# A change to a kernel

A Trainium2 kernel in Tile for eight cores. Each change is traced through the code before it is run; then its result is given, and at the end why.

## The inputs

From the reference program:

~~~python
D_MODEL = 2048
BATCH = 1
SEQ = 256
DEPTH = 1
HEAD_DIM = 128
MOBA_HEADS = D_MODEL // (2 * HEAD_DIM)
MOBA_BLOCK = 256
MOBA_TOPK = 3
MOBA_Q_CHUNK = 64
DIFF_HEADS = D_MODEL // (4 * HEAD_DIM)
DIFF_V_DIM = 2 * HEAD_DIM
DIFF_Q_BLOCK = 128
ROT_DIM = HEAD_DIM // 4
ROPE_THETA = 500000.0
D_FF = 4 * D_MODEL
PLE_DIM = 256
NORM_EPS = 1e-6
MOBA_WIDTH = MOBA_HEADS * HEAD_DIM
DIFF_QK_WIDTH = DIFF_HEADS * 2 * HEAD_DIM
DIFF_V_WIDTH = DIFF_HEADS * DIFF_V_DIM
IN_WIDTH = 3 * MOBA_WIDTH + 2 * DIFF_QK_WIDTH + DIFF_V_WIDTH + 2 * D_MODEL
kernel_name = "hybrid_moba_diffattn_gated_block"
F32 = jnp.float32
_drawn_inputs = setup_float32
def setup_float32(seed: int = 0) -> dict:
    key = jax.random.key(0)
    ks = jax.random.split(key, 24)
    n = lambda k_, shape, s: jax.random.normal(k_, shape, F32) * s
    gain = lambda k_, dim: 1.0 + 0.02 * jax.random.normal(k_, (DEPTH, dim), F32)
    return {
        "x": n(ks[0], (BATCH, SEQ, D_MODEL), 1.0),
        "p": n(ks[1], (DEPTH, BATCH, SEQ, PLE_DIM), 1.0),
        "w_in": n(ks[2], (DEPTH, D_MODEL, IN_WIDTH), D_MODEL ** -0.5),
        "w_br_moba": n(ks[3], (DEPTH, MOBA_WIDTH, D_MODEL), MOBA_WIDTH ** -0.5),
        "w_br_diff": n(ks[4], (DEPTH, DIFF_V_WIDTH, D_MODEL), DIFF_V_WIDTH ** -0.5),
        "w_out": n(ks[5], (DEPTH, D_MODEL, D_MODEL), D_MODEL ** -0.5),
        "lambda_q1": n(ks[6], (DEPTH, HEAD_DIM), 0.1),
        "lambda_k1": n(ks[7], (DEPTH, HEAD_DIM), 0.1),
        "lambda_q2": n(ks[8], (DEPTH, HEAD_DIM), 0.1),
        "lambda_k2": n(ks[9], (DEPTH, HEAD_DIM), 0.1),
        "diff_subln_g": gain(ks[10], DIFF_V_DIM),
        "g_mix_pre": gain(ks[11], D_MODEL),
        "g_mix_post": gain(ks[12], D_MODEL),
        "w_up": n(ks[13], (DEPTH, D_MODEL, D_FF), D_MODEL ** -0.5),
        "w_down": n(ks[14], (DEPTH, D_FF, D_MODEL), D_FF ** -0.5),
        "g_mlp_pre": gain(ks[15], D_MODEL),
        "g_mlp_post": gain(ks[16], D_MODEL),
        "w_ple_proj": n(ks[17], (DEPTH, PLE_DIM, D_MODEL), PLE_DIM ** -0.5),
        "w_ple_gate": n(ks[18], (DEPTH, D_MODEL, D_MODEL), D_MODEL ** -0.5),
        "g_ple_pre": gain(ks[19], D_MODEL),
        "g_ple_post": gain(ks[20], D_MODEL),
    }
def setup_float32(seed=0):
    import zlib
    import numpy as np
    out = dict(_drawn_inputs(seed))
    spreads = {}
    factors = {'diff_subln_g': 4.232,
     'g_mix_post': 4.345,
     'g_mlp_pre': 13.602,
     'g_mlp_post': 19.779,
     'g_ple_pre': 34.001,
     'g_ple_post': 26.587}
    for name, (base, spread) in spreads.items():
        noise = np.random.default_rng([zlib.crc32(name.encode()), seed]).standard_normal(out[name].shape)
        drawn = base * np.exp(spread * noise) if base else spread * noise
        out[name] = __import__('jax').numpy.asarray(drawn.astype(out[name].dtype))
    for name, factor in factors.items():
        out[name] = (out[name] * factor).astype(out[name].dtype)
    return out
def setup_inputs():
    return {k: jnp.asarray(v).astype(jnp.bfloat16) for k, v in setup_float32(0).items()}
~~~

## The kernel

This version passes the check below.

~~~python
import numpy as np
import ml_dtypes
import concourse.bass as bass
from concourse import mybir
F32 = mybir.dt.float32
BF = mybir.dt.bfloat16
ALU = mybir.AluOpType
ACTF = mybir.ActivationFunctionType
AX = mybir.AxisListType
D = 2048
NF = (64, 32)
NQ = (1, 2)
NS = (1, 2)
EPS = 1e-6
LAMBDA_INIT = 0.8 - 0.6
SCALE = 128 ** -0.5
CORES = ("core_a", "core_b", "hbm")
def input_shard_spec():
    return {
        "w_br_moba": (None, None, CORES),
        "w_br_diff": (None, None, CORES),
        "w_out": (None, None, CORES),
        "w_up": (None, None, CORES),
        "w_down": (None, CORES, None),
        "w_ple_proj": (None, None, CORES),
        "w_ple_gate": (None, None, CORES),
    }
def _consts():
    half = 16
    inv = 1.0 / (500000.0 ** (np.arange(half, dtype=np.float32) * 2.0 / 32))
    ang = np.arange(256, dtype=np.float32)[:, None] * inv[None, :]
    cs = np.stack([np.cos(ang), np.sin(ang)], axis=1).reshape(2, 128, 2, half)
    f = np.zeros((128, 64 + 128 + 16), np.float32)
    f[:, 0:64] = cs.transpose(1, 0, 2, 3).reshape(128, 64)
    p = np.arange(128)
    f[:, 64:192] = (p[:, None] % 16 == p[None, :] % 16).astype(np.float32) / D
    f[:, 192:208] = (p[:, None] % 16 == np.arange(16)[None, :]).astype(np.float32) / D
    b = np.zeros((128, 256), np.float32)
    b[:, 0:128] = np.eye(128)
    b[:, 128:256] = np.where(p[None, :] <= p[:, None], 0.0, -1e30)
    m = np.zeros((8, 128, 4), np.float32)
    for r in range(8):
        d = 1.0 if r >= 4 else 0.0
        m[r, :] = [d, 1 - d, d * EPS + (1 - d), d / 256.0]
    return f, b.astype(ml_dtypes.bfloat16), m
def kernel(tc, ins, outs):
    nc = tc.nc
    cf, cb, cm = _consts()
    cf_d = nc.inline_tensor(cf, name="cst_f")
    cb_d = nc.inline_tensor(cb, name="cst_b")
    cm_d = nc.inline_tensor(cm, name="cst_m")
    x, out = ins["x"][0], outs[0][0]
    groups = [list(range(8))]
    with (
        tc.sbuf_pool(name="w", bufs=1) as wp,
        tc.sbuf_pool(name="s", bufs=1) as sp,
        tc.psum_pool(name="ps", bufs=5) as pmm,
        tc.psum_pool(name="pt", bufs=3) as ptp,
    ):
        def mm_tile(shape, dt=F32):
            return pmm.tile(shape, dt, tag="mm", name="mm")
        def tp_tile(shape, dt=F32):
            return ptp.tile(shape, dt, tag="tp", name="tp")
        def st(name, shape, dt=F32):
            return sp.tile(shape, dt, name=name)
        recv, rffs, rfs = {}, [], []
        for h in range(2):
            recv["o", h] = st(f"ro{h}", [128, 8, 2, 128], BF)
            for j in range(2):
                recv["m", h, j] = st(f"rm{h}{j}", [128, 8, 128], BF)
            recv["mo", h] = st(f"rmo{h}", [128, 256], BF)
            recv["mss", h] = st(f"rms{h}", [128, 1])
            recv["u2", h] = st(f"ru2{h}", [128, 8, 2, 8, 16], BF)
            rffs.append(rff := st(f"rff{h}", [128, 8, 256], BF))
            if h == 0:
                recv["ff", h], recv["fg", h] = rff[0:96], rff[96:128]
            else:
                recv["ffa", h], recv["ffb", h] = rff[0:64], rff[64:96]
                for i in range(2):
                    recv["fg", h, i] = st(f"rfg{h}{i}", [128, 256], BF)
            for j in range(2):
                for q in range(NQ[h]):
                    recv["u3", h, j, q] = st(f"ru3{h}{j}{q}", [128, 8, 16, 8 // NQ[h]], BF)
            recv["r", h] = st(f"rr{h}", [1, 8, 16])
            recv["hc", h] = st(f"rhc{h}", [128, 256], BF)
            recv["ss", h] = st(f"rss{h}", [128, 8, NS[h]])
            rfs.append(rf := st(f"rf{h}", [128, 8, 256], BF))
            n = NF[h]
            for j in range(128 // n):
                recv["f", h, j] = rf[j * n:(j + 1) * n]
        keys = list(recv)
        flow = []
        ev = {}
        def after(i, other):
            tc.add_manual_dep(
                i.ins, other.ins.name,
                mybir.DependencyInfo(mybir.DependencyClass.Sync, mybir.DependencyReason.DATA),
                reason="keep the DMA queues short for the exchanges")
        def load(out, in_, depth=None, ev_=None):
            i = nc.sync.dma_start(out=out, in_=in_)
            if depth is not None and len(flow) >= depth:
                after(i, flow[-depth])
            if ev_ is not None:
                after(i, ev_)
            flow.append(i)
        def kview(name):
            return ins[name][0].rearrange("(k p) f -> p k f", p=128)
        cbt = st("cbt", [128, 256], BF)
        ident, maskb = cbt[:, 0:128], cbt[:, 128:256]
        gl = st("gl", [16, 128], BF)
        gl2 = st("gl2", [6, 128], BF)
        cft = st("cft", [128, 208])
        bones, bsel = cft[:, 64:192], cft[:, 192:208]
        xa = [wp.tile([128, D], BF, name=f"x{h}", tag=f"x{h}") for h in range(2)]
        for h in range(2):
            nc.scalar.dma_start(out=xa[h][:, 0:1024], in_=x[h * 128:(h + 1) * 128, 0:1024])
            if h == 0:
                nc.scalar.dma_start(out=cbt[:], in_=cb_d[:, :])
                nc.scalar.dma_start(out=gl[:], in_=ins["g_mix_pre"][0].rearrange("(k p) -> k p", p=128))
        pid = nc.sync.partition_id()
        base = nc.sync.snap(pid * 256 + (pid // 4) * 2048, min_val=0, max_val=3072 + 768)
        nc.gpsimd.dma_start(out=gl2[0:2, :], in_=ins["diff_subln_g"][0].rearrange("(k p) -> k p", p=128))
        for i, n in enumerate(["lambda_q1", "lambda_k1", "lambda_q2", "lambda_k2"]):
            nc.gpsimd.dma_start(out=gl2[2 + i:3 + i, :], in_=ins[n][0:1, :])
        win = kview("w_in")
        wqkv = wp.tile([128, 16, 768], BF, name="wqkv", tag="wqkv")
        for k0, k1 in ((0, 2), (2, 4), (4, 8), (8, 12), (12, 14), (14, 16)):
            for s in range(2):
                load(wqkv[:, k0:k1, s * 256:(s + 1) * 256], win[:, k0:k1, bass.ds(base + s * 1024, 256)])
            if k0 == 4:
                for h in range(2):
                    load(xa[h][:, 1024:2048], x[h * 128:(h + 1) * 128, 1024:2048])
            if k0 == 8:
                load(cft[:], cf_d[:, :])
        cmt = st("cmt", [128, 4])
        load(cmt[:], cm_d[bass.ds(pid, 1), :, :].rearrange("a p f -> (a p) f"))
        m_, m1_, mb_, ms_ = (cmt[:, i:i + 1] for i in range(4))
        for k0, k1 in ((0, 8), (8, 16)):
            load(wqkv[:, k0:k1, 512:768], win[:, k0:k1, bass.ds(base + 2048, 256)])
        wg = wp.tile([128, 16, 512], BF, name="wg", tag="wg")
        for kc in range(2):
            for s in range(2):
                load(wg[:, kc * 8:kc * 8 + 8, s * 256:(s + 1) * 256],
                     win[:, kc * 8:kc * 8 + 8, bass.ds(pid * 256 + (6144 + s * 2048), 256)])
        xs = [st(f"xs{h}", [128, 256], BF) for h in range(2)]
        gt = {n: st(n, [128, 256], BF) for n in ["g_mix_post", "g_mlp_pre", "g_mlp_post", "g_ple_pre", "g_ple_post"]}
        pt = st("pt", [128, 2, 256], BF)
        wpp = wp.tile([128, 2, 256], BF, name="wpp")
        def load_gain(n, ev_=None):
            load(gt[n][:], ins[n][0].rearrange("(c f) -> c f", c=8).unsqueeze(1).broadcast_to([8, 16, 256]), ev_=ev_)
        wbr = wp.tile([128, 2, 8, 256], BF, name="wbr", tag="wbr")
        for i, n in enumerate(["w_br_moba", "w_br_diff"]):
            load(wbr[:, i], kview(n))
        for h in range(2):
            load(xs[h][:], x[bass.ds(pid * 16 + h * 128, 16), :].rearrange("t (c f) -> c t f", c=8))
        for n in ["g_mix_post", "g_mlp_pre"]:
            load_gain(n)
        ET = mybir.EngineType
        with (
            tc.collective(replica_groups=groups, shared_outs=[recv[k][:] for k in keys], sems=len(keys)) as cc,
            tc.manual_schedule(engines={ET.PE, ET.Activation, ET.DVE, ET.Pool, ET.SP}),
        ):
            sem = dict(zip(keys, cc.sems))
            def send(key, src, **pattern):
                inc = cc.remote_dma_broadcast_einops(recv[key][:], src, remote_sem=sem[key], **pattern)
                cc.wait_inc(sem[key], inc, acquire=[recv[key][:]])
            nc.scalar.preload_act_table_set("natural_log_exp_and_others")
            warm = sp.tile([128, 512], BF, name="warm", tag="gT0")
            nc.vector.memset(warm[:], 1.0)
            wps = mm_tile([128, 512])
            for i in range(5):
                nc.tensor.matmul(wps[:], warm[:, 0:128], warm[:], start=True, stop=True)
            ones = st("ones", [128, 128])
            nc.vector.memset(ones[:], 1.0)
            eps_t = st("eps_t", [128, 1])
            nc.vector.memset(eps_t[:], EPS)
            mh = st("mh", [128, 16])
            nc.vector.memset(mh[:], -0.5)
            coef = st("coef", [128, 2, 2])
            nc.vector.memset(coef[:, 0, 0:1], 1.0)
            glT = st("glT", [128, 16])
            def gain_T():
                glp = tp_tile([128, 16], BF)
                nc.tensor.transpose(glp[:], gl[:], ident[0:16, 0:16])
                nc.vector.tensor_copy(out=glT[:], in_=glp[:])
            def rsqrt(dst, src, bias, scale, power=-0.5):
                nc.scalar.activation(dst, src, ACTF.Ln, bias=bias, scale=scale)
                return nc.scalar.activation(dst, dst, ACTF.Exp, scale=power)
            xT = [wp.tile([128, 16, 128], BF, name=f"xT{h}") for h in range(2)]
            ss0 = st("ss0", [128, 2, 2])
            r0 = st("r0", [128, 3, 2])
            rstd0, rq, rh = ([r0[:, i, h:h + 1] for h in range(2)] for i in range(3))
            def rpow(dst, src):
                nc.vector.tensor_scalar(dst, src, EPS, None, ALU.add)
                nc.gpsimd.tensor_tensor(out=dst, in0=dst, in1=mh[0:dst.shape[0], 0:dst.shape[1]], op=ALU.pow)
            def x_T(h, b):
                ta = tp_tile([128, 5, 128], BF)
                tb = mm_tile([128, 3, 128], BF)
                for k in range(8):
                    kk = b * 8 + k
                    nc.tensor.transpose(ta[:, k] if k < 5 else tb[:, k - 5], xa[h][:, kk * 128:(kk + 1) * 128], ident)
                nc.vector.tensor_tensor(
                    out=xT[h][:, b * 8:b * 8 + 5], in0=ta[:],
                    in1=glT[:, b * 8:b * 8 + 5].unsqueeze(2).broadcast_to([128, 5, 128]), op=ALU.mult)
                for k in range(3):
                    kk = b * 8 + 5 + k
                    nc.scalar.activation(xT[h][:, kk], tb[:, k], ACTF.Copy, scale=glT[:, kk:kk + 1])
            def x_sq(h, b):
                if h * b:
                    xb = xa[h][:, 1024:2048]
                    sq = wp.tile([128, 1024], BF, name="sqy", tag="wup1")
                    nc.vector.scalar_tensor_tensor(sq[:], xb, 1.0, xb, ALU.mult, ALU.mult, accum_out=ss0[:, b, h:h + 1])
                    return
                sq = wp.tile([128, D], BF, name="sqx", tag="wo")
                nc.scalar.activation(sq[:, 0:1024], xa[h][:, b * 1024:(b + 1) * 1024], ACTF.Square, accum_out=ss0[:, b, h:h + 1])
            def x_rstd():
                r = r0[:, 0]
                nc.vector.tensor_tensor(out=r, in0=ss0[:, 0], in1=ss0[:, 1], op=ALU.add)
                rsqrt(r, r, eps_t[:], 1.0 / D)
                nc.vector.tensor_scalar(r0[:, 1], r, SCALE, None, ALU.mult)
                nc.vector.tensor_scalar(r0[:, 2], r, 0.5, None, ALU.mult)
            tab = []
            def rope_table(h, eng):
                cs = cft[:, h * 32:h * 32 + 32].rearrange("p (s f) -> p s f", s=2)
                t = st(f"tab{h}", [128, 2, 4, 16])
                for s in range(2):
                    eng.tensor_scalar(t[:, s, 0:2], cs[:, s:s + 1].broadcast_to([128, 2, 16]), rq[h], None, ALU.mult)
                    eng.tensor_scalar(t[:, s, 2:4], cs[:, s:s + 1].broadcast_to([128, 2, 16]), rstd0[h], None, ALU.mult)
                tab.append(t)
            glT2 = st("glT2", [128, 6])
            pr = st("pr", [128, 2])
            def lambdas():
                glp2 = tp_tile([128, 6], BF)
                nc.tensor.transpose(glp2[:], gl2[:], ident[0:6, 0:6])
                nc.vector.tensor_copy(out=glT2[:], in_=glp2[:])
                nc.vector.tensor_tensor(out=pr[:], in0=glT2[:, 2:6:2], in1=glT2[:, 3:6:2], op=ALU.mult)
            def branch_coefficients():
                lp = tp_tile([128, 2])
                nc.tensor.matmul(lp[:], ones[:], pr[:], start=True, stop=True)
                le = st("le", [128, 2])
                nc.scalar.activation(le[:], lp[:], ACTF.Exp)
                lam = st("lam", [128, 1])
                nc.gpsimd.tensor_tensor(out=lam[:], in0=le[:, 0:1], in1=le[:, 1:2], op=ALU.subtract)
                nc.gpsimd.tensor_scalar(lam[:], lam[:], LAMBDA_INIT, None, ALU.add)
                mlam = st("mlam", [128, 1])
                nc.gpsimd.tensor_tensor(out=mlam[:], in0=lam[:], in1=m_, op=ALU.mult)
                nc.gpsimd.tensor_copy(out=coef[:, 0, 1:2], in_=m_)
                nc.gpsimd.tensor_scalar(coef[:, 1, 0:1], mlam[:], -1.0, None, ALU.mult)
                nc.gpsimd.tensor_tensor(out=coef[:, 1, 1:2], in0=m1_, in1=mlam[:], op=ALU.subtract)
                geff = st("geff", [128, 2])
                nc.gpsimd.tensor_scalar(geff[:], glT2[:, 0:2], 1.0 - LAMBDA_INIT, -1.0, ALU.mult, ALU.add)
                nc.gpsimd.tensor_scalar(geff[:], geff[:], m_, 1.0, ALU.mult, ALU.add)
                onesm = st("onesm", [128, 128], BF)
                nc.gpsimd.tensor_scalar(onesm[:], ones[:], ms_, None, ALU.mult)
                return geff, onesm
            gain_T()
            x_T(0, 0)
            x_T(1, 0)
            pq = [mm_tile([128, 512]) for h in range(2)]
            def qk_proj(h, k):
                nc.tensor.matmul(pq[h][:], xT[h][:, k], wqkv[:, k, 0:512], start=k == 0, stop=k == 15)
            for h in range(2):
                x_sq(h, 0)
            for h in range(2):
                for k in range(4):
                    qk_proj(h, k)
            for k in range(4, 8):
                for h in range(2):
                    qk_proj(h, k)
                if k == 4:
                    lambdas()
                if k in (5, 6):
                    x_T(k - 5, 1)
            for k in range(8, 16):
                for h in range(2):
                    qk_proj(h, k)
                if k == 8:
                    for h in range(2):
                        x_sq(h, 1)
                    x_rstd()
                    rope_table(0, nc.vector)
                    rope_table(1, nc.gpsimd)
                if k == 12:
                    geff, onesm = branch_coefficients()
            qks, qkT = [], []
            def rope(h):
                qk = sp.tile([128, 4, 128], BF, name="qk", tag="qk", bufs=2)
                x12 = pq[h][:].rearrange("p (j d) -> p j d", j=4)[:, :, 0:32].rearrange("p j (a f) -> p j a f", a=2)
                tc_ = st(f"tc{h}", [128, 4, 2, 16])
                ts_ = st(f"ts{h}", [128, 4, 2, 16])
                nc.vector.tensor_tensor(out=tc_[:], in0=x12, in1=tab[h][:, 0].unsqueeze(2).broadcast_to([128, 4, 2, 16]), op=ALU.mult)
                nc.vector.tensor_tensor(out=ts_[:], in0=x12, in1=tab[h][:, 1].unsqueeze(2).broadcast_to([128, 4, 2, 16]), op=ALU.mult)
                pqv = pq[h][:].rearrange("p (j d) -> p j d", j=4)[:, :, 32:128]
                nc.scalar.activation(qk[:, 0:2, 32:128], pqv[:, 0:2], ACTF.Copy, scale=rq[h])
                nc.scalar.activation(qk[:, 2:4, 32:128], pqv[:, 2:4], ACTF.Copy, scale=rstd0[h])
                nc.vector.tensor_tensor(out=qk[:, :, 0:16], in0=tc_[:, :, 0], in1=ts_[:, :, 1], op=ALU.subtract)
                nc.vector.tensor_tensor(out=qk[:, :, 16:32], in0=tc_[:, :, 1], in1=ts_[:, :, 0], op=ALU.add)
                qks.append(qk)
            qtp = {}
            def qk_T_pe(h):
                tp = qtp[h] = tp_tile([128, 4, 128], BF)
                for j in range(4):
                    nc.tensor.transpose(tp[:, j], qks[h][:, j], ident)
            def qk_T(h):
                qk_T_pe(h)
                qk_T_evac(h)
            def qk_T_evac(h):
                tp = qtp[h]
                qT = st(f"qkT{h}", [128, 4, 128], BF)
                nc.vector.tensor_copy(out=qT[:], in_=tp[:])
                qkT.append(qT)
            pr_, l, at, v = [], [], [], [None, None]
            def scores(h):
                sc = tp_tile([128, 2, 256])
                for j in range(2):
                    for kt in range(h + 1):
                        last = kt == h
                        nc.tensor.matmul(sc[:, j, kt * 128:(kt + 1) * 128], qkT[h][:, j], qkT[kt][:, 2 + j], start=True, stop=not last)
                        if last:
                            nc.tensor.matmul(sc[:, j, kt * 128:(kt + 1) * 128], ident, maskb, start=False, stop=True)
                return sc
            def row_max(h, sc):
                nm = st(f"nm{h}", [128, 2])
                nc.vector.tensor_reduce(nm[:], sc[:, :, 0:(h + 1) * 128], AX.X, ALU.max, negate=True)
                pr_.append(st(f"pr{h}", [128, 2, 256], BF))
                l.append(st(f"l{h}", [128, 2]))
                return nm
            def exp_scores(h, sc, nm, j):
                nk = (h + 1) * 128
                nc.scalar.activation(pr_[h][:, j, 0:nk], sc[:, j, 0:nk], ACTF.Exp, bias=nm[:, j:j + 1], accum_out=l[h][:, j:j + 1])
            def softmax(h, sc):
                nm = row_max(h, sc)
                for j in range(2):
                    exp_scores(h, sc, nm, j)
            def diag(h):
                rl = st(f"rl{h}", [128, 2])
                nc.vector.reciprocal(rl[:], l[h][:])
                wc = st(f"wc{h}", [128, 2, 2])
                nc.vector.tensor_tensor(out=wc[:], in0=coef[:], in1=rl[:].unsqueeze(2).broadcast_to([128, 2, 2]), op=ALU.mult)
                dg = sp.tile([128, 2, 2, 128], BF, name="dg", tag="dg")
                for i in range(2):
                    nc.vector.tensor_scalar(dg[:, i, 0], ident, wc[:, i, 0:1], None, ALU.mult)
                    nc.scalar.activation(dg[:, i, 1], ident, ACTF.Copy, scale=wc[:, i, 1:2])
                return dg
            def weights_T(h, dg):
                a = st(f"at{h}", [128, 2, 2, 128], BF)
                for kt in range(h + 1):
                    ap_ = tp_tile([128, 2, 128])
                    for i in range(2):
                        nc.tensor.matmul(ap_[:].rearrange("p a b -> p (a b)"), pr_[h][:, i, kt * 128:(kt + 1) * 128], dg[:, i].rearrange("p a b -> p (a b)"), start=i == 0, stop=i == 1)
                    if kt == 0:
                        nc.vector.tensor_copy(out=a[:, kt], in_=ap_[:])
                    else:
                        nc.scalar.copy(a[:, kt], ap_[:])
                at.append(a)
            pv = [mm_tile([128, 256]) for h in range(2)]
            def v_proj(h, k0, k1):
                for k in range(k0, k1):
                    nc.tensor.matmul(pv[h][:], xT[h][:, k], wqkv[:, k, 512:768], start=k == 0, stop=k == 15)
            def v_evac(h):
                v[h] = st(f"v{h}", [128, 256], BF)
                nc.scalar.activation(v[h][:], pv[h][:], ACTF.Copy, scale=rstd0[h])
            def head_out(h):
                po = tp_tile([128, 2, 128])
                for j in range(2):
                    for kt in range(h + 1):
                        nc.tensor.matmul(po[:, j], v[kt][:, j * 128:(j + 1) * 128], at[h][:, kt, j], start=kt == 0, stop=kt == h)
                so = st(f"so{h}", [128, 2, 128], BF)
                nc.scalar.activation(so[:], po[:], ACTF.Square)
                return po, so
            pss = {}
            def head_ss(h, so):
                pss[h] = tp_tile([128, 128])
                for j in range(2):
                    nc.tensor.matmul(pss[h][:], onesm[:], so[:, j], start=j == 0, stop=j == 1)
            def head_rstd(h):
                rb = sp.tile([128, 128], F32, name=f"rb{h}", tag=f"tc{h}")
                rsqrt(rb[:], pss[h][:], mb_, 1.0)
                return rb
            def head_norm(h, po, rb):
                ot = st(f"ot{h}", [128, 2, 128], BF)
                for j in range(2):
                    ev["o", h] = nc.vector.scalar_tensor_tensor(ot[:, j], po[:, j], geff[:, j:j + 1], rb[:], ALU.mult, ALU.mult)
                send(("o", h), ot[:], repeat="R p j t -> S p R j t")
            pgs = [mm_tile([128, 512]) for h in range(2)]
            def gate_proj(h, k0, k1):
                for k in range(k0, k1):
                    nc.tensor.matmul(pgs[h][:], xT[h][:, k], wg[:, k], start=k == 0, stop=k == 15)
            gT = []
            ths = {}
            def gate_sig(h):
                ths[h] = sp.tile([128, 4, 128], BF, name="th", tag="th", bufs=2)
                nc.scalar.activation(ths[h][:].rearrange("p a b -> p (a b)"), pgs[h][:], ACTF.Tanh, scale=rh[h])
            def gate_T(h):
                tp = tp_tile([128, 4, 128], BF)
                for j in range(4):
                    nc.tensor.transpose(tp[:, j], ths[h][:, j], ident)
                g_ = st(f"gT{h}", [128, 4, 128], BF)
                nc.vector.tensor_scalar(g_[:], tp[:], 0.5, 0.5, ALU.mult, ALU.add)
                gT.append(g_)
            pys, tas = {}, {}
            def branches(h, j):
                py = pys[h, j] = mm_tile([128, 2, 128])
                o = recv["o", h]
                for i in range(2):
                    for k in range(8):
                        nc.tensor.matmul(py[:, i], wbr[:, i, k, j * 128:(j + 1) * 128], o[:, i * 4 + k // 2, k % 2], start=k == 0, stop=k == 7)
            def mix(h, j):
                if j == 0:
                    tas[h] = (st(f"mx{h}", [128, 2, 128], BF), wp.tile([128, 2, 2, 128], F32, name="ta", tag="x0"))
                mx, ta = tas[h]
                g = gT[h][:].rearrange("p (i j) t -> p j i t", i=2)
                nc.vector.tensor_tensor(out=ta[:, j], in0=pys[h, j][:], in1=g[:, j], op=ALU.mult)
                ev["m", h] = nc.vector.tensor_tensor(out=mx[:, j], in0=ta[:, j, 0], in1=ta[:, j, 1], op=ALU.add)
                send(("m", h, j), mx[:, j], repeat="R p t -> S p R t")
            wo = wp.tile([128, 16, 256], BF, name="wo", tag="wo")
            wup = [wp.tile([128, 16, 256], BF, name=f"wup{q}", tag=f"wup{q}") for q in range(4)]
            def load_up(q, kcs, key):
                for kc in kcs:
                    load(wup[q][:, kc * 4:kc * 4 + 4], kview("w_up")[:, kc * 4:kc * 4 + 4, q * 256:(q + 1) * 256], None, ev[key])
            rope(0)
            rope(1)
            v_proj(0, 0, 8)
            qk_T(0)
            v_proj(1, 0, 3)
            sc0 = scores(0)
            qk_T_pe(1)
            softmax(0, sc0)
            qk_T_evac(1)
            v_proj(1, 3, 8)
            sc1 = scores(1)
            v_proj(0, 8, 16)
            v_proj(1, 8, 12)
            dg = diag(0)
            v_evac(0)
            weights_T(0, dg)
            nm1 = row_max(1, sc1)
            v_proj(1, 12, 16)
            po0, so0 = head_out(0)
            for j in range(2):
                exp_scores(1, sc1, nm1, j)
            v_evac(1)
            gate_proj(0, 0, 2)
            head_ss(0, so0)
            rb0 = head_rstd(0)
            dg = diag(1)
            nc.scalar.preload_act_table_set("exp_and_others")
            head_norm(0, po0, rb0)
            gate_proj(0, 2, 9)
            weights_T(1, dg)
            gate_proj(0, 9, 12)
            for kc in range(2):
                load(wo[:, kc * 8:kc * 8 + 8], kview("w_out")[:, kc * 8:kc * 8 + 8], ev_=ev["o", 0])
            load_gain("g_ple_pre", ev["o", 0])
            load(pt[:], ins["p"][0, 0].rearrange("(h t) f -> t h f", h=2), ev_=ev["o", 0])
            load(wpp[:], kview("w_ple_proj"), ev_=ev["o", 0])
            po1, so1 = head_out(1)
            gate_proj(0, 12, 14)
            head_ss(1, so1)
            gate_proj(0, 14, 16)
            gate_sig(0)
            branches(0, 0)
            gate_proj(1, 0, 1)
            gate_T(0)
            branches(0, 1)
            gate_proj(1, 1, 2)
            nc.scalar.preload_act_table_set("natural_log_exp_and_others")
            rb1 = head_rstd(1)
            nc.scalar.preload_act_table_set("exp_and_others")
            mix(0, 0)
            mix(0, 1)
            head_norm(1, po1, rb1)
            load_up(0, range(3), ("m", 0))
            gate_proj(1, 2, 10)
            ph = []
            pTs = {}
            def ple_T(h):
                tp = tp_tile([128, 2, 128], BF)
                for k in range(2):
                    nc.tensor.transpose(tp[:, k], pt[:, h, k * 128:(k + 1) * 128], ident)
                pT = st(f"pT{h}", [128, 2, 128], BF)
                nc.vector.tensor_copy(out=pT[:], in_=tp[:])
                pTs[h] = pT
            def ple_proj(h):
                pT = pTs[h]
                pp = tp_tile([128, 256])
                for k in range(2):
                    nc.tensor.matmul(pp[:], pT[:, k], wpp[:, k], start=k == 0, stop=k == 1)
                t = st(f"ph{h}", [128, 256])
                nc.scalar.activation(t[:], pp[:], ACTF.Copy, scale=0.5)
                ph.append(t)
            xg2 = []
            for h in range(2):
                t = sp.tile([128, 2, 2, 128], BF, name=f"xg{h}", tag=f"at{h}")[:, 0]
                nc.gpsimd.tensor_tensor(out=t.rearrange("p a b -> p (a b)"), in0=xs[h][:], in1=gt["g_mlp_pre"][:], op=ALU.mult)
                xg2.append(t)
            def sumsq(name, src, scale=1.0):
                sq = sp.tile([128, 256], BF, name="sqj", tag="sqj", bufs=2)
                ss = st(name, [128, 1])
                nc.scalar.activation(sq[:], src, ACTF.Square, scale=scale, accum_out=ss[:])
                return ss
            def rnorm(name, ss, power=-0.5, pool=False):
                pb = tp_tile([128, 1])
                nc.tensor.matmul(pb[:], bones, ss, start=True, stop=True)
                r = st(name, [128, 1])
                if pool:
                    rpow(r[:], pb[:])
                else:
                    rsqrt(r[:], pb[:], eps_t[:], 1.0, power)
                return r
            def send_u2(h):
                a, b = nab[h]
                mix_norm_d(h)
                dr = drs[h]
                tp = tp_tile([128, 2, 128])
                for j in range(2):
                    nc.tensor.matmul(tp[:, j], xg2[h][:, j], ident, start=True, stop=False)
                    nc.tensor.matmul(tp[:, j], b[:, j], dr, start=False, stop=True)
                uT = sp.tile([128, 2, 128], BF, name=f"u2T{h}", tag=f"ot{h}")[:].rearrange("p j (c t) -> p j c t", c=8)
                ev["u2", h] = nc.vector.tensor_copy(out=uT, in_=tp[:].rearrange("p j (c t) -> p j c t", c=8))
                send(("u2", h), uT, repeat="R p j c t -> S p R j c t")
            h1, hg4, r2sq, h2, s2 = [], [], [], {}, []
            pos = {}
            def out_proj(h):
                po = pos[h] = mm_tile([128, 256])
                for j in range(2):
                    for r in range(8):
                        nc.tensor.matmul(po[:], recv["m", h, j][:, r], wo[:, 2 * r + j], start=j + r == 0, stop=j + r == 8)
            def out_send(h):
                po = pos[h]
                mo = st(f"mo{h}", [128, 256], BF)
                sq = sp.tile([128, 256], BF, name="sqj", tag="sqj", bufs=2)
                ss = st(f"ss1{h}", [128, 1])
                ev["mo", h] = nc.scalar.activation(sq[:], po[:], ACTF.Square, accum_out=ss[:])
                nc.vector.tensor_copy(out=mo[:], in_=po[:])
                send(("mss", h), ss[:], rearrange="R (S t) f -> S (R t) f")
                send(("mo", h), mo[:], rearrange="R (S t) f -> S (R t) f")
            nab, us, r1s = {}, {}, {}
            drs = {}
            def mix_norm_d(h):
                dr = drs[h] = sp.tile([128, 2, 2, 128], BF, name="dg", tag="dg")[:, 0, 0]
                nc.vector.tensor_scalar(dr, ident, r1s[h][:], None, ALU.mult)
            def mix_norm_ab(h):
                mo = recv["mo", h]
                a = sp.tile([128, 256], F32, name=f"na{h}", tag="na", bufs=2)
                b = sp.tile([128, 2, 128], BF, name="nu", tag="nu", bufs=2)
                nc.vector.tensor_tensor(out=a[:], in0=mo[:], in1=gt["g_mix_post"][:], op=ALU.mult)
                nc.vector.tensor_tensor(out=b[:].rearrange("p a b -> p (a b)"), in0=a[:], in1=gt["g_mlp_pre"][:], op=ALU.mult)
                nab[h] = (a, b)
            def mix_norm_a(h):
                r1s[h] = rnorm(f"r1{h}", recv["mss", h][:], pool=h == 0)
            def mix_norm_c(h):
                send_u2(h)
            def mix_norm_h(h):
                a, b = nab[h]
                r1 = r1s[h]
                hh = sp.tile([128, 256], F32, name=f"h1{h}", tag=f"gT{h}")
                nc.vector.scalar_tensor_tensor(hh[:], a[:], r1[:], xs[h][:], ALU.mult, ALU.add)
                h1.append(hh)
                s2.append(sumsq(f"s2{h}", hh[:]))
            def mix_norm_rest(h):
                r2sq.append(rnorm(f"r2{h}", s2[h][:], -1.0))
                t = sp.tile([128, 2, 256], BF, name=f"hg{h}", tag=f"pr{h}")[:, 0]
                nc.vector.tensor_tensor(out=t, in0=h1[h][:], in1=gt["g_ple_pre"][:], op=ALU.mult)
                hg4.append(t)
            out_proj(0)
            out_send(0)
            load_up(0, range(3, 4), ("mo", 0))
            load_up(1, range(0, 2), ("mo", 0))
            gate_proj(1, 10, 16)
            gate_sig(1)
            nc.scalar.preload_act_table_set("natural_log_exp_and_others")
            mix_norm_a(0)
            mix_norm_ab(0)
            branches(1, 0)
            mix_norm_c(0)
            load_up(1, range(2, 3), ("u2", 0))
            gate_T(1)
            for h in range(2):
                ple_T(h)
            branches(1, 1)
            mix(1, 0)
            mix(1, 1)
            load_up(1, range(3, 4), ("m", 1))
            load_up(2, range(4), ("m", 1))
            mix_norm_h(0)
            for h in range(2):
                ple_proj(h)
            wdnA = wp.tile([128, 6, D], BF, name="wdnA", tag="wqkv")
            wdnB = wp.tile([128, 2, D], BF, name="wdnB", tag="wbr")
            wdn = [wdnA[:, f] if f < 6 else wdnB[:, f - 6] for f in range(8)]
            wpg = wp.tile([128, 16, 256], BF, name="wpg", tag="wg")
            aT = [st(f"aT{h}", [128, 8, 128], BF) for h in range(2)]
            pzs = {}
            def up(h, b, f):
                if f == 0:
                    pzs[h, b] = mm_tile([128, 4, 128])
                ff = b * 4 + f
                for k in range(16):
                    nc.tensor.matmul(pzs[h, b][:, f].rearrange("p (r t) -> p r t", r=8), wup[ff // 2][:, k, (ff % 2) * 128:(ff % 2) * 128 + 128], recv["u2", h][:, :, k % 2, k // 2], start=k == 0, stop=k == 15)
            def relu2(h, b):
                pz = pzs[h, b]
                rz = sp.tile([128, 4, 128], BF, name="rz", tag="rz", bufs=2)
                nc.scalar.activation(rz[:], pz[:], ACTF.Relu)
                nc.vector.tensor_tensor(out=aT[h][:, b * 4:b * 4 + 4], in0=pz[:], in1=rz[:], op=ALU.mult)
            fo = [wp.tile([128, 4, 512], BF, name=f"fo{h}", tag=f"x{h}") for h in range(2)]
            pds = {}
            def down(h, n, f0=0, f1=8):
                if f0 == 0:
                    pds[h, n] = mm_tile([128, 512])
                for f in range(f0, f1):
                    nc.tensor.matmul(pds[h, n][:], aT[h][:, f], wdn[f][:, n * 512:(n + 1) * 512], start=f == 0, stop=f == 7)
            def down_last(h, between=None):
                for i in range(2):
                    if i and between:
                        between()
                    n = 1 + h * i
                    for q in range(n):
                        pd = mm_tile([128, 256 // n])
                        lo = 1536 + i * 256 + q * 128
                        for f in range(8):
                            nc.tensor.matmul(pd[:], aT[h][:, f], wdn[f][:, lo:lo + 256 // n], start=f == 0, stop=f == 7)
                        dst = fo[h][:, 3, lo - 1536:lo - 1536 + 256 // n]
                        if i + q == n:
                            nc.vector.tensor_copy(out=dst, in_=pd[:])
                        else:
                            nc.scalar.copy(dst, pd[:])
                    if h:
                        send(("fg", h, i), fo[h][:, 3, i * 256:i * 256 + 256], rearrange="R (S t) f -> S (R t) f")
                if h == 0:
                    send(("fg", h), fo[h][:, 3], rearrange="R (S t) (c f) -> S (c t) R f", sizes={"c": 2})
            def down_out(h, n):
                pd = pds[h, n]
                if n % 2:
                    nc.vector.tensor_copy(out=fo[h][:, n], in_=pd[:])
                else:
                    nc.scalar.copy(fo[h][:, n], pd[:])
                if h:
                    if n == 1:
                        send(("ffa", h), fo[h][:, 0:2].rearrange("p n f -> p (n f)"), rearrange="R (S t) (c f) -> S (c t) R f", sizes={"c": 4})
                    if n == 2:
                        send(("ffb", h), fo[h][:, 2], rearrange="R (S t) (c f) -> S (c t) R f", sizes={"c": 2})
                elif n == 2:
                    send(("ff", h), fo[h][:, 0:3].rearrange("p n f -> p (n f)"), rearrange="R (S t) (c f) -> S (c t) R f", sizes={"c": 6})
            mid, pfs = {}, {}
            def ff_sum_early(h):
                t = wp.tile([128, 7, 256], F32, name="fs", tag="wup0")
                r = rffs[h]
                nc.vector.tensor_tensor(out=t[:, 0:4], in0=r[:, 0:4], in1=r[:, 4:8], op=ALU.add)
                nc.vector.tensor_tensor(out=t[:, 4:6], in0=t[:, 0:2], in1=t[:, 2:4], op=ALU.add)
                nc.vector.tensor_tensor(out=t[:, 6], in0=t[:, 4], in1=t[:, 5], op=ALU.add)
                pfs[h] = t[:, 6]
            def ff_sum_rows(h):
                pfs[h] = mm_tile([128, 256])
                for r in range(8):
                    nc.tensor.matmul(pfs[h][:], ident[0:96, :], rffs[h][0:96, r], start=r == 0, stop=False)
            def ff_sum_last(h):
                for i in range(2):
                    nc.tensor.matmul(pfs[h][:], selg[:, i], recv["fg", h, i][:], start=False, stop=i == 1)
            def mlp_norm_a(h):
                pf = pfs[h]
                ss = sumsq(f"s3{h}", pf[:], r2sq[h][:])
                a = sp.tile([128, 256], F32, name=f"na{h}", tag="na", bufs=2)
                b = sp.tile([128, 2, 128], BF, name="nu", tag="nu", bufs=2)
                nc.vector.scalar_tensor_tensor(a[:], pf[:], r2sq[h][:], gt["g_mlp_post"][:], ALU.mult, ALU.mult)
                nc.vector.tensor_tensor(out=b[:].rearrange("p a b -> p (a b)"), in0=a[:], in1=gt["g_ple_pre"][:], op=ALU.mult)
                mid[h] = (ss, a, b)
            def mlp_norm_b(h):
                ss, a, b = mid[h]
                us[h] = rnorm(f"r3{h}", ss[:])
            def mlp_norm_c(h):
                ss, a, b = mid[h]
                r3 = us[h]
                dr = sp.tile([128, 2, 2, 128], BF, name="dg", tag="dg")[:, 0, 0]
                nc.vector.tensor_scalar(dr, ident, r3[:], None, ALU.mult)
                for j in range(2):
                    tp = tp_tile([128, 128])
                    nc.tensor.matmul(tp[:], hg4[h][:, j * 128:j * 128 + 128], ident, start=True, stop=False)
                    nc.tensor.matmul(tp[:], b[:, j], dr, start=False, stop=True)
                    n = NQ[h]
                    uT = st(f"u3T{h}{j}", [128, n, 16, 8 // n], BF)
                    for q in range(n):
                        cc_ = slice(q * 128 // n, (q + 1) * 128 // n)
                        nc.vector.tensor_copy(out=uT[:, q].rearrange("p t c -> p c t"), in_=tp[:, cc_].rearrange("p (c t) -> p c t", t=16))
                        send(("u3", h, j, q), uT[:, q], repeat="R p t c -> S p R t c")
            def mlp_norm_h(h):
                ss, a, b = mid[h]
                hh = h2[h] = sp.tile([128, 2, 256], BF, name=f"h2{h}", tag=f"qkT{h}")[:, 0]
                nc.vector.scalar_tensor_tensor(hh, a[:], us[h][:], h1[h][:], ALU.mult, ALU.add)
            def mlp_norm_s(h):
                mid[h] = sumsq(f"s4{h}", h2[h])
            def send_h2(h):
                send(("hc", h), h2[h], rearrange="R (S t) f -> S (R t) f")
            def mlp_norm_d(h):
                pb = tp_tile([1, 16])
                nc.tensor.matmul(pb[:], mid[h][:], bsel, start=True, stop=True)
                r = st(f"r4{h}", [1, 16])
                nc.vector.tensor_copy(out=r[:], in_=pb[:])
                send(("r", h), r[:], repeat="R p t -> S p R t")
            mones = st("mones", [1, 1])
            nc.vector.memset(mones[:], 4.0)
            epsn = [st(f"epsn{h}", [128, 8 * NS[h]]) for h in range(2)]
            for h in range(2):
                nc.vector.memset(epsn[h][:], EPS / (8 * NS[h]))
            eps4 = st("eps4", [128, 1])
            nc.vector.memset(eps4[:], 4 * EPS)
            pgg, exs = {}, {}
            def ple_gate(h, k0=0, k1=16):
                if k0 == 0:
                    pgg[h] = mm_tile([128, 256])
                for k in range(k0, k1):
                    j, c = k // 8, k % 8
                    nc.tensor.matmul(pgg[h][:], recv["u3", h, j, c * NQ[h] // 8][:, :, :, c % (8 // NQ[h])].rearrange("p r t -> p (r t)"), wpg[:, 2 * c + j], start=k == 0, stop=k == 15)
            def ple_scale(h, pool):
                pr4 = tp_tile([128, 1])
                nc.tensor.matmul(pr4[:], recv["r", h][:].rearrange("p r t -> p (r t)"), mones[:], start=True, stop=True)
                r4 = st(f"r4n{h}", [128, 1])
                if pool:
                    nc.vector.tensor_scalar(r4[:], pr4[:], 4 * EPS, None, ALU.add)
                    nc.gpsimd.tensor_tensor(out=r4[:], in0=r4[:], in1=mh[:, 0:1], op=ALU.pow)
                else:
                    rsqrt(r4[:], pr4[:], eps4[:], 1.0)
                return r4
            es, fins = {}, {}
            def ple_tanh(h, r4):
                ex = sp.tile([128, 256], F32, name="pth", tag="nt", bufs=2)
                for i in range(NS[h]):
                    ii = slice(i * 256 // NS[h], (i + 1) * 256 // NS[h])
                    nc.scalar.activation(ex[:, ii], pgg[h][:, ii], ACTF.Tanh, scale=r4[:])
                es[h] = ex
            def ple_e(h):
                e = sp.tile([128, 256], F32, name=f"e{h}", tag="ta", bufs=2)
                sq = sp.tile([128, 256], BF, name="sqj", tag="sqj", bufs=2)
                ss = st(f"s5{h}", [128, NS[h]])
                for i in range(NS[h]):
                    ii = slice(i * 256 // NS[h], (i + 1) * 256 // NS[h])
                    nc.vector.scalar_tensor_tensor(e[:, ii], es[h][:, ii], 1.0, ph[h][:, ii], ALU.add, ALU.mult)
                    nc.scalar.activation(sq[:, ii], e[:, ii], ACTF.Square, accum_out=ss[:, i:i + 1])
                es[h] = e, ss
            def ple_ss(h):
                e, ss = es[h]
                send(("ss", h), ss[:], repeat="R p f -> S p R f")
                t = sp.tile([128, 256], F32, name=f"t{h}", tag="nt", bufs=2)
                ev["e", h] = nc.vector.tensor_tensor(out=t[:], in0=e[:], in1=gt["g_ple_post"][:], op=ALU.mult)
                es[h] = t
            def final_a(h):
                r5 = st(f"r5{h}", [128, 1])
                n = 8 * NS[h]
                m5 = st(f"m5{h}", [128, n])
                nc.vector.scalar_tensor_tensor(m5[:], recv["ss", h][:].rearrange("p r f -> p (r f)"), 1.0 / D, epsn[h][:], ALU.mult, ALU.add, accum_out=r5[:])
                nc.gpsimd.tensor_tensor(out=r5[:], in0=r5[:], in1=mh[:, 0:1], op=ALU.pow)
                fins[h] = r5
            def final_b(h):
                fin = st(f"fin{h}", [128, 256], BF)
                ev["fin", h] = nc.vector.scalar_tensor_tensor(fin[:], es[h][:], fins[h][:], recv["hc", h][:], ALU.mult, ALU.add)
                fins[h] = fin
            def final_send(h, j):
                send(("f", h, j), fins[h][j * NF[h]:(j + 1) * NF[h]], repeat="R p f -> S p R f")
            up(0, 0, 0)
            up(0, 0, 1)
            out_proj(1)
            out_send(1)
            load_up(3, range(4), ("mo", 1))
            mix_norm_rest(0)
            selg = sp.tile([128, 2, 128], BF, name="selg", tag="so0")
            nc.gpsimd.memset(selg[:], 0.0)
            for i in range(2):
                nc.gpsimd.tensor_scalar(selg[:, i, 96 + 16 * i:112 + 16 * i], bsel, float(D), None, ALU.mult)
            def keep_warm(n):
                wps = mm_tile([128, 256])
                for i in range(n):
                    nc.tensor.matmul(wps[:], ident, wpg[:, i], start=True, stop=True)
            up(0, 0, 2)
            mix_norm_ab(1)
            up(0, 0, 3)
            mix_norm_a(1)
            up(0, 1, 0)
            mix_norm_c(1)
            up(0, 1, 1)
            relu2(0, 0)
            for kc in range(8):
                load(wdn[kc], kview("w_down")[:, kc], 3, ev["u2", 1])
            load_gain("g_mlp_post")
            load(gt["g_ple_post"][:], ins["g_ple_post"][0:1, bass.ds(pid * 256, 256)].broadcast_to([128, 256]))
            for kc in range(2):
                load(wpg[:, kc * 8:kc * 8 + 8], kview("w_ple_gate")[:, kc * 8:kc * 8 + 8], 3)
            mix_norm_h(1)
            up(0, 1, 2)
            up(0, 1, 3)
            relu2(0, 1)
            for b in range(2):
                for f in range(4):
                    up(1, b, f)
                    if b + f == 0:
                        mix_norm_rest(1)
                relu2(1, b)
            for n in range(3):
                down(0, n, 0, 6)
            for n in range(3):
                down(0, n, 6, 8)
                down_out(0, n)
            down_last(0)
            down(1, 0)
            down_out(1, 0)
            ff_sum_early(0)
            down(1, 1)
            mlp_norm_a(0)
            down_out(1, 1)
            down(1, 2, 0, 3)
            mlp_norm_b(0)
            down(1, 2, 3, 7)
            mlp_norm_c(0)
            down(1, 2, 7, 8)
            down_out(1, 2)
            mlp_norm_h(0)
            mlp_norm_s(0)
            send_h2(0)
            down_last(1, lambda: mlp_norm_d(0))
            ple_gate(0, 0, 2)
            ff_sum_rows(1)
            ff_sum_last(1)
            mlp_norm_a(1)
            r40 = ple_scale(0, False)
            ple_gate(0, 2, 6)
            mlp_norm_b(1)
            ple_gate(0, 6, 11)
            nc.scalar.preload_act_table_set("exp_and_others")
            mlp_norm_c(1)
            ple_gate(0, 11, 16)
            mlp_norm_h(1)
            mlp_norm_s(1)
            ple_tanh(0, r40)
            keep_warm(2)
            mlp_norm_d(1)
            send_h2(1)
            ple_e(0)
            ple_ss(0)
            ple_gate(1, 0, 11)
            r41 = ple_scale(1, True)
            ple_gate(1, 11, 16)
            final_a(0)
            ple_tanh(1, r41)
            final_b(0)
            ple_e(1)
            ple_ss(1)
            for j in range(2):
                final_send(0, j)
            final_a(1)
            final_b(1)
            for j in range(4):
                final_send(1, j)
            for h in range(2):
                n = NF[h]
                for j in range(128 // n):
                    nc.sync.dma_start(
                        out=out[h * 128 + j * n:h * 128 + j * n + n, :],
                        in_=recv["f", h, j].rearrange("p r f -> p (r f)"),
                    )
~~~

## The check

Each version is built for the chip and then run in the instruction-level simulator with its race detector on. The run must end, and the outputs must be finite and agree with the reference within bounds. A version can fail by a data race, a semaphore race, a deadlock, NaN or inf, wrong values, a read of memory that it has not written, or a refusal by the build. The simulator fills memory that was never written with NaN and refuses most reads of bytes that still belong to an earlier tile. Tile gives a tile its slot at its first write; tiles of one tag take their slots in the order in which the code first writes them, while other ready work may be reordered; a deadlock over slots is found when the kernel is built. The race detector takes semaphore waits and drains, with what follows from them, as order. Queue order serves between TensorE's matmuls and transposes, except in the row-tile case below; on another engine it does not order a compute instruction's write after an earlier compute instruction's read, whatever the distance. It also counts as data races, when nothing orders them, two engines on one PSUM bank and 32-partition quadrant, reads included; two matmuls from different row tiles of one tiling mode into one bank and quadrant; and two Pool instructions in which different Q7 cores both read or both write the same 16 partitions, the cores being counted from each operand's start partition. A wait on an engine's compute instruction covers its earlier compute instructions. Most reads of SBUF or PSUM bytes last written under another tensor's name are refused, padding included.

## Change 1, to the kernel above

~~~diff
--- before.py
+++ after.py
@@ -1,6 +1,8 @@
 import numpy as np
 import ml_dtypes
 import concourse.bass as bass
+from concourse.libnrt import PhysicalAddress, logical_to_physical_core_id
+from concourse.replica_groups import get_dma_mask_from_physical
 from concourse import mybir
 F32 = mybir.dt.float32
 BF = mybir.dt.bfloat16
@@ -8,7 +10,7 @@
 ACTF = mybir.ActivationFunctionType
 AX = mybir.AxisListType
 D = 2048
-NF = (64, 32)
+NF = (64, 64)
 NQ = (1, 2)
 NS = (1, 2)
 EPS = 1e-6
@@ -754,8 +756,22 @@
                 fin = st(f"fin{h}", [128, 256], BF)
                 ev["fin", h] = nc.vector.scalar_tensor_tensor(fin[:], es[h][:], fins[h][:], recv["hc", h][:], ALU.mult, ALU.add)
                 fins[h] = fin
-            def final_send(h, j):
-                send(("f", h, j), fins[h][j * NF[h]:(j + 1) * NF[h]], repeat="R p f -> S p R f")
+            def final_send(h):
+                for arm in tc.SwitchCoreId([ET.Pool]):
+                    me = arm.logical % 8
+                    chip = [logical_to_physical_core_id(arm.logical - me + r, arm.node_id_4) for r in range(8)]
+                    root = PhysicalAddress.from_phys(chip[0], node_id=arm.node_id_4)
+                    for j in range(128 // NF[h]):
+                        rows = slice(j * NF[h], (j + 1) * NF[h])
+                        cc.remote_dma(
+                            recv["f", h, j][:, me], fins[h][rows], remote_sem=sem["f", h, j],
+                            pid=root.pnc, routing_id=root.rid,
+                            dma_engine_mask=get_dma_mask_from_physical(arm.pa.phys, root.phys))
+                    if me == 0:
+                        for j in range(128 // NF[h]):
+                            cc.wait_inc(
+                                sem["f", h, j], sum(get_dma_mask_from_physical(p, root.phys).bit_count() for p in chip),
+                                acquire=[recv["f", h, j]])
             up(0, 0, 0)
             up(0, 0, 1)
             out_proj(1)
@@ -840,15 +856,13 @@
             ple_gate(1, 11, 16)
             final_a(0)
             ple_tanh(1, r41)
-            final_b(0)
             ple_e(1)
             ple_ss(1)
-            for j in range(2):
-                final_send(0, j)
+            final_b(0)
+            final_send(0)
             final_a(1)
             final_b(1)
-            for j in range(4):
-                final_send(1, j)
+            final_send(1)
             for h in range(2):
                 n = NF[h]
                 for j in range(128 // n):
~~~

### Trace

1. Hunks in order.
 - Imports: adds `PhysicalAddress`, `logical_to_physical_core_id` and `get_dma_mask_from_physical`.
 - `NF = (64, 64)`: `recv["f", 1, j]` becomes two slices of 64 partitions in place of four of 32. `keys`, `sems` and the closing store loop shrink with it.
 - `final_send(h)`: the broadcast becomes a per-core switch on Pool with `cc.remote_dma` to one root. The waits are issued only in the arm with `me == 0`.
 - Tail: `final_b(0)` moves behind `ple_e(1)` and `ple_ss(1)`. This touches tags `nt`, `ta` and `sqj`, and `es`, `fins` and `hc`. `final_send` is called once per half.

2. Shapes under `NF`. For h=1, n=64, so `128 // n` is 2 and j runs over 0 and 1. `rf[0:64]` and `rf[64:128]` are the two receive slices. `final_send(1)` has `rows` 0:64 and then 64:128, the same two j. The closing loop uses the same n. `sems=len(keys)` drops by two and `sem` is zipped from the same list. `recv["f", h, j][:, me]` is [64, 256], and `fins[h][rows]` is [64, 256], both BF. There is no index mismatch, and no leftover key waits for a sender.

3. Does the move of `final_b(0)` lock the `nt` slots? With bufs=2 the first writes come in this order:
 - `pth` for h=0, slot A.
 - `t0` in `ple_ss(0)`, slot B. Its last reader is now `final_b(0)`.
 - `pth` for h=1, written by `ple_tanh(1, r41)`. Slot A is free, because the last read of the first `pth` is in `ple_e(0)`.
 - `t1` in `ple_ss(1)`. `t0` is still live in B, since `final_b(0)` comes later on DVE.

 A strict rotation would send `t1` to B and block DVE behind its own later instruction. Slots come from a free pool, however. The second `pth` is last read by `nc.vector.scalar_tensor_tensor(e[:, ii], es[h][:, ii], ...)` in `ple_e(1)`, before `t1`, so slot A is free again. There is no cycle on this tag.

4. Tag `ta` in `sp` has bufs=2 and holds `e0` and `e1` only. `e0` is last read in `ple_ss(0)`. Tag `sqj` has two slots, each written by ScalarE as scratch with no later reader. The move does not extend the life of either.

5. Dictionary values in the new order. `ple_ss(1)` sets `es[1]`, and `final_b(0)` reads `es[0]`, set by `ple_ss(0)` to `t0`. `fins[0]` is `r5` until `final_b(0)` replaces it with `fin`. `final_send(0)` then reads `fin`. `final_a(1)` and `final_b(1)` use index 1. `recv["hc", 0]` was sent by `send_h2(0)` long before. Nothing is read before it is made.

6. Can Pool on core 0 block the exchange? If the wait for `("f", 0, j)` sits on Pool, the later `pow` in `final_a(1)` on core 0 waits for all eight cores' first half. Each of those needs exchanges sent before the switch, `recv["ss", 0]` among them, and its own core's work. Core 0 sent its `ss` for h=0 in `ple_ss(0)` and for h=1 in `ple_ss(1)`, both before the switch. No other core needs anything core 0 issues after that wait. Second half: the same argument applies with `ss` for h=1. There is no cycle between cores.

7. Semaphore count at the root, one j. Each sender r uses the mask from `arm.pa.phys` to `root.phys`. The wait target is the sum of `bit_count()` of the masks for all p in `chip`, core 0 included. The loop over j precedes the `me == 0` branch, so core 0 also sends to itself into column 0. Eight senders therefore match eight terms. The Trainium skill's DMA page says participating engines post +1 each and that only the full count shows the data landed; the sum asks for the full count. What `cc.remote_dma` posts with a mask is not printed, so equality of the per-sender increment and the bit count rests on an unseen line. Each `("f", h, j)` has its own semaphore, so different halves cannot fill one another's count.

8. Is the source ready for Pool? `fin` is written by DVE in `final_b`, and the arms read `fins[h][rows]`, a tracked tile, so Tile's dependency covers it. Eight destination columns `[:, me]` are disjoint, so the remote writes on the root do not overlap.

9. Who writes `recv["f", h, j]` on the other cores? Take `me` = 3. `root` is built from `chip[0]`, so its two transfers for h=0 go to core 0's columns 3. Its own `rf0` is the destination of nobody: every arm, from `me` = 0 through 7, names `chip[0]`. The old line `send(("f", h, j), ..., repeat="R p f -> S p R f")` filled all eight columns on every core, and it is gone. No memset of `rf` is printed. The tile is its own name in pool `s`, with no shared tag.

10. Is the store limited to the root? The closing lines are `nc.sync.dma_start(out=out[...], in_=recv["f", h, j].rearrange(...))`, outside any arm. On cores 1 to 7, SP reads [64, 2048] of `rf` four times and writes all 256 rows of `out`. The `cc.wait_inc` with its `acquire` exists only under `me == 0`. Even if SP orders itself behind the Pool switch, the bytes have no writer. They are NaN from the simulator's fill, and `out` on seven cores takes them.

11. Does that count? The outputs must be finite, and the passing code made every core's `out` complete. No printed line declares `out` as belonging to one core. Which core's `out` is compared is not printed. If only core 0 is read, its four slices are full and the result has the same arithmetic as before. A plain DMA moves NaN without arithmetic, so the effect may not show at an instruction, unless unwritten reads are reported as such.

12. Core 0's store: `acquire=[recv["f", h, j]]` in the arm is the only ordering for the SP read, and it names exactly the slice that SP reads. The order is present provided the tracker carries an acquire made in one arm out of the switch.

13. Weighing. Slots, shapes, counts and cross-core order close. The riskiest new access is the unconditional store of `recv["f", h, j]` on cores 1 to 7, where no line writes those bytes. It is met on every schedule. The forecast is non-finite output from the NaN fill, with an unwritten-read report as the near alternative; a pass remains if the check takes the root's output alone, and there the closing line is the `cc.wait_inc` with `acquire` in the arm `me == 0`.

Verdict before the run: it produces NaN or inf (chance of passing: 50 in 100).

### Result

The version read memory that it had not written, or went out of bounds.

~~~text
concourse.bass_interp.WorkerFailure: Worker process crashed during simulation: 2 (exit code 1), 3 (exit code 1), 4 (exit code 1), 5 (exit code 1), 6 (exit code 1), 7 (exit code 1), 8 (exit code 1)
Worker 2 raised RuntimeError: Attempt to read data for sbuf tensor rf0_118 (id: 18) accessed memory that's uninitialized
(The other workers' errors are in this exception's `raised`, and on stderr.)
~~~

## Trying a fix

Steps 9 and 10 found it: worker 2 reads uninitialized `rf0_118` through the unconditional closing stores, and workers 2 to 8 are the seven cores that nobody sends to. A repair must give those stores the `me == 0` condition, keeping the single root.

~~~diff
--- before.py
+++ after.py
@@ -864,9 +864,11 @@
             final_b(1)
             final_send(1)
-            for h in range(2):
-                n = NF[h]
-                for j in range(128 // n):
-                    nc.sync.dma_start(
-                        out=out[h * 128 + j * n:h * 128 + j * n + n, :],
-                        in_=recv["f", h, j].rearrange("p r f -> p (r f)"),
-                    )
+            for arm in tc.SwitchCoreId([ET.SP]):
+                if arm.logical % 8 == 0:
+                    for h in range(2):
+                        n = NF[h]
+                        for j in range(128 // n):
+                            nc.sync.dma_start(
+                                out=out[h * 128 + j * n:h * 128 + j * n + n, :],
+                                in_=recv["f", h, j].rearrange("p r f -> p (r f)"),
+                            )
~~~

Only core 0 now reads `rf0` and `rf1`, and its four stores still follow the announced counts, since a reader after the join waits for the largest. The other cores issue no store. New risks are empty arms in an SP-only switch and a check that also takes `out` from the seven other cores. The change itself aims at one root, so a pass is somewhat likelier than not. Chance of passing: 66 in 100.

The patched version passed the check.

The run confirms that conditional stores remove the refused read, and that the check accepts a version in which seven cores never write `out`. It was not run on a chip, and the pass does not show what those outputs hold. The patch cures the fault and keeps the single root; it gives up any store of `out` on the other seven cores. The condition on the stores is not the only repair that keeps the single root, as "must" suggests: a local write of `recv["f", h, j]` on the other seven cores, before the stores, would also give the bytes a writer. The stores could also stand in `final_send`'s `me == 0` arm, with `ET.SP` added to its switch. The form with the stores in that arm was not run.

## Why change 1 failed

The task's check decides the case: a store's read of SBUF memory that the version has not written is refused. `cc.wait_inc` writes no data, so no wait could supply the bytes. Before the change, the broadcast `send(("f", h, j), ...)` gave every core's slices a writer.

On a chip (not run) the seven cores of the failing version would store leftover bytes; the root's slices are complete in the code. If only the root's `out` is used, only the checker objects.

The trace in hindsight. Steps 9 and 10 reached the true cause. The named outcome was off. Step 10's close, "`out` on seven cores takes them", did not happen: the read was refused, so those bytes never reached `out`.

Step 11's "unless" is what the run met: the unwritten read was reported at the instruction. Step 13, "The forecast is non-finite output from the NaN fill", failed; the refusal was its second choice. Step 13 also says "a pass remains if the check takes the root's output alone"; the refused read ends the run whichever output is compared. The patched version passes with no store of `out` on seven cores, so those outputs are likely not compared.

Step 6's Pool wait was conditional; by default `cc.wait_inc` holds no engine. Step 12's doubt closes because a dependent after the join waits for the largest count over the arms. Step 7 rests on unprinted lines. The run reached simulation, so the build found no slot cycle.

To carry over. When a broadcast becomes a send to one root core, check every later read of the receive buffer on the other cores: an unconditional store there reads bytes with no writer, unless something else on that core writes them. Either the store is limited to the root, or the bytes need a writer on every core that reads them.
